# A change to a kernel

A Trainium2 kernel in raw Bass. Each change is traced through the code before it is run; then its result is given, and at the end why.

## The inputs

From the reference program:

~~~python
D_MODEL = 1024
BATCH = 1
SEQ = 512
DEPTH = 2
CHUNK = 64
N_A = max(1, DEPTH // 2)
N_B = DEPTH - N_A
GDN_HEADS = 8
GDN_HEAD_DIM = 128
GDN_WIDTH = GDN_HEADS * GDN_HEAD_DIM
CONV_WIDTH = 4
SB_HEADS = 16
SB_HEAD_DIM = 64
SB_WIDTH = SB_HEADS * SB_HEAD_DIM
Q_BLOCK = 128
EPS = 1e-6
DEPTH_2 = 1
HEAD_DIM = 64
MIX_WIDTH = D_MODEL
FOURIER_WIDTH = MIX_WIDTH // 2
ATTN_WIDTH = MIX_WIDTH - FOURIER_WIDTH
N_FOURIER_GROUPS = FOURIER_WIDTH // HEAD_DIM
N_SLOTS = ATTN_WIDTH // HEAD_DIM
DILATED_CONFIGS = ((128, 1), (512, 4), (2048, 16))
N_CFG = len(DILATED_CONFIGS)
N_ATTN_HEADS = N_SLOTS * N_CFG
QKV_WIDTH = N_ATTN_HEADS * HEAD_DIM
IN_WIDTH = 2 * FOURIER_WIDTH + 3 * QKV_WIDTH + ATTN_WIDTH
SPLIT_POINTS = tuple(int(p) for p in np.cumsum([FOURIER_WIDTH, FOURIER_WIDTH, QKV_WIDTH, QKV_WIDTH, QKV_WIDTH]))
NORM_EPS = 1e-6
MASK_VALUE = -1e30
_drawn_inputs = setup_inputs
def setup_inputs(seed=0):
    out = dict(first_inputs(seed))
    for name, value in second_inputs(seed + 1).items():
        if name != "x":
            out[name + "_2"] = value
    return out
def setup_inputs(seed=0):
    import zlib
    import numpy as np
    out = dict(_drawn_inputs(seed))
    spreads = {}
    factors = {'norm_g': 7.386,
     'b_ada': 2.792,
     'o_gain_a': 8.0,
     'kv_norm_g': 8.0,
     'b_ada_kv': 8.0,
     'k_gain': 8.0,
     'q_gain_b': 8.0,
     'norm_w_2': 6.51,
     'q_norm_w_2': 8.0,
     'k_norm_w_2': 8.0}
    for name, (base, spread) in spreads.items():
        noise = np.random.default_rng([zlib.crc32(name.encode()), seed]).standard_normal(out[name].shape)
        drawn = base * np.exp(spread * noise) if base else spread * noise
        out[name] = __import__('jax').numpy.asarray(drawn.astype(out[name].dtype))
    for name, factor in factors.items():
        out[name] = (out[name] * factor).astype(out[name].dtype)
    return out
~~~

## The kernel

This version passes the check below. Parts that the changes do not touch are left out, as marked.

~~~python
from contextlib import ExitStack
import numpy as np
import concourse.bass as bass
from concourse import mybir
F32 = mybir.dt.float32
F32R = mybir.dt.float32r
BF16 = mybir.dt.bfloat16
I32 = mybir.dt.int32
ALU = mybir.AluOpType
ACT = mybir.ActivationFunctionType
LN_EXP = "natural_log_exp_and_others"
SIGMOID = "sigmoid_and_others"
T, D = 512, 1024
KD = D // 128
NT = T // 128
HG, CH = 8, 64
# ... lines 17 to 24 left out
for _name, _n in (("ident", 128), ("band", 128), ("eps", 1), ("first32", 1), ("ones", 128), ("onesbd", 128), ("tri", 128), ("half0", 128), ("half1", 128),
# ... lines 26 to 31 left out
def constants():
# ... lines 33 to 38 left out
    put("ident", p == c)
# ... lines 40 to 85 left out
def mixer_stack(nc, x, c, norm_g, w_ada, b_ada, w_in_a, conv_w_a, a_log_a, dt_bias_a, o_gain_a, w_out_a,
# ... lines 87 to 89 left out
    with ctx:
# ... lines 91 to 112 left out
        ident, ones, onesbd, tri = C("ident"), C("ones"), C("onesbd"), C("tri")
# ... lines 114 to 138 left out
        with ExitStack() as scope:
            egt = sb("egt", [128, 2, 512], F32, scope)
            dec = sb("dec", [128, 2, 4, CH], F32, scope)
            ntm = sb("ntm", [128, 4, 4, CH], F32, scope)
# ... lines 143 to 148 left out
        with ExitStack() as A:
# ... lines 150 to 163 left out
            qkvT = sb("qkvT", [128, 24, T], F32, A)
# ... lines 165 to 244 left out
        ps = ctx.enter_context(nc.psum_tensor("ps", [128, 8, 512], F32))
        dense = [ps[:, b, :] for b in range(4)]
        XT, attnT = xa[:, :, :, 0, :], xa[:, :, :, 1, :]
        xr = qkvT[:, 16:24, :]
# ... lines 249 to 290 left out
        halves = [sum(kind == "t" for _, _, kind in blocks[:d]) for d in range(len(blocks))]
        def unit_used(eng, d, s):
            if blocks[d][2] == "ch":
                eng.wait_ge(dense_full, 4 * d + 2 * s + 2)
            elif s == 0:
                eng.wait_ge(half_done, halves[d] + 1)
# ... lines 297 to 309 left out
        EARLIER, LATER = slice(0, 256), slice(256, 512)
# ... lines 311 to 328 left out
        (v_tp, v_evac, k_tp, k_evac, g_bc, kkqk, eg_t, dm_done, dec_done, qd_done, attn_done, nt_done, xt1_done, xin_done,
         x_evac, yi_init, y_full, yi_done, xn_full, w_full, w_evac) = (sem(n) for n in (
             "v_tp", "v_evac", "k_tp", "k_evac", "g_bc", "kkqk", "eg_t", "dm_done", "dec_done", "qd_done", "attn_done",
# ... lines 332 to 341 left out
             "pv_full", "yb_done", "ybhi_done", "yblo_done", "v_shifted"))
        (fc_loaded, fourier_full, fourier_dve, pf_done, yf_done, va_zero, sco_full,
         sco_done, exp_done, pt_full, pt_done, wv_full, n_done, st_full, st_done, mixw_act, mixw_dve, pk_full, mixp_done,
         mixhi_done, mixlo_done, out2_done, stored) = (sem(n) for n in (
             "fc_loaded", "fourier_full", "fourier_dve", "pf_done", "yf_done", "va_zero", "sco_full", "sco_done", "exp_done", "pt_full", "pt_done", "wv_full", "n_done", "st_full",
             "st_done", "mixw_act", "mixw_dve", "pk_full", "mixp_done", "mixhi_done", "mixlo_done", "out2_done", "stored"))
        bf_ready, mixt_done, row_done, mod_full = (sem(n) for n in ("bf_ready", "mixt_done", "row_done", "mod_full"))
        bat_done, rb_kept, kd_evac, xt_init = (sem(n) for n in ("bat_done", "rb_kept", "kd_evac", "xt_init"))
        gated_sums, sta_full, sta_done, yf_step = (sem(n) for n in ("gated_sums", "sta_full", "sta_done", "yf_step"))
        os_done, mc_done, roots_moved = sem("os_done"), sem("mc_done"), sem("roots_moved")
        beta_done, xt_moved, xin_turned = sem("beta_done"), sem("xt_moved"), sem("xin_turned")
        x_tile = [sem(f"x_tile{i}") for i in range(NT)]
        xt_full_dve, xt_dve, rowsq_done, xr_done, mods_pair = (sem(n) for n in (
            "xt_full_dve", "xt_dve", "rowsq_done", "xr_done", "mods_pair"))
        part_full, part_root, part_u, part_hi, part_lo = (sem(n) for n in (
            "part_full", "part_root", "part_u", "part_hi", "part_lo"))
        picks_ready, last_silu = sem("picks_ready"), sem("last_silu")
        cz_done = sem("cz_done")
        v_moved = [sem(f"v_moved{s}") for s in range(2)]
        bias_loaded = [sem(f"bias_loaded{s}") for s in range(2)]
        v_inc = [32] * NT + [64] * (2 * NT)
        v_count = [sum(v_inc[n % 2:n:2]) for n in range(len(v_inc))]
        block = ctx.enter_context(nc.Block())
        def v_stage(n):
            return (pT2 if n in (6, 7) else yst if n in (2, 3, 10, 11) else vst)[:, n % 2, :]
        def heads(ap):
            return ap.rearrange("p (i h) -> p i h", h=HG)
        def shares():
            return gt[:, 7:9, :].rearrange("p a b -> p (a b)")
        def out_bank(b, t):
            return ps[:, t if b == 0 else (4, 6, 0, 1)[t], :]
        def tiles64(ap):
            return ap[:, 0:256].rearrange("p (i n) -> p i n", i=NT)
        def half_bank(bank, s):
            return ps[:, bank, 256 * s:256 * s + 256].rearrange("p (i n) -> p i n", i=NT)
        def both(bank):
            return ps[:, bank, :].rearrange("p (i n) -> p i n", i=2 * NT)
        def of_pair(ap, h):
            return ap[:, h:h + 2, :, :].rearrange("p h i n -> p (h i) n")
        def step(p, lv, s):
            return 10 * p + 2 * lv + s
        W_BANKS = ((6, 1), (3, 2))
        X_BANKS = (2, 6)
        FOLD_BANKS = (4, 5, 7, 6)
        def half_of(h, c):
            return c if h < HG // 2 else 1 - c
        def side(n):
            return slice(64 * n, 64 * n + 64)
        def step_beta(ap):
            return ap.rearrange("p (i c k) -> p i c k", i=NT, c=2)
        def v_bank(h):
            return 1 if h == 1 else 4
        def k_bank(h):
            return 2 if h == 1 else 5
        def g_bank(h):
            return 0 if h == 0 else 3
        ROUNDS = 3 * KD
        TURNED, VALUED, YB = 2, 3, 5
        def round_tiles(r):
            return (((3, 0),), ((2, 0),), ((1, 0), (0, 256)))[r % 3]
        def width(r):
            return 384 if r % 3 else 512
        def logits(r):
            return ps[:, 2 * (r % 2):2 * (r % 2) + 2, 0:width(r)]
        def of_round(ap, r):
            return ap[:, r % 3, 0:2 * width(r)].rearrange("p (e n) -> p e n", e=2)
        def turned(r):
            return (wt_even, wt_odd)[r % 2]
        def shared_out(r):
            return r % 3 in ()
        def shared_before(r):
            return sum(shared_out(n) for n in range(r))
        def even(ap, b):
            return ap.rearrange("p i (n two b) -> p i n two b", two=2, b=b)[:, :, :, 0, :]
        def odd(ap, b):
            return ap.rearrange("p i (n two b) -> p i n two b", two=2, b=b)[:, :, :, 1, :]
        @block.sync
        def _(sp):
# ... lines 420 to 426 left out
            def load(r, halves=(0, 1)):
                what, n = order[r]
                for s in halves:
# ... lines 430 to 490 left out
        def _(pool):
# ... lines 492 to 516 left out
            def masked_sums(p):
                for s in range(2):
                    h = 2 * p + s
                    if p:
                        pool.wait_ge(attn_done, h - 1)
                    pool.tensor_tensor(dec[:, s, :, :], C("decmask").unsqueeze(1).broadcast_to([128, NT, CH]),
                                       heads(gt[:, 7, :])[:, :, h].unsqueeze(2).broadcast_to([128, NT, CH]),
                                       ALU.subtract).then_inc(mc_done, 1)
            def decayed_queries(p):
                for s in range(2):
# ... lines 527 to 529 left out
                    pool.tensor_tensor(qkvT[:, h, :], qkvT[:, h, :], egt[:, s, :], ALU.mult).then_inc(qd_done, 1)
# ... lines 531 to 556 left out
            for t in range(NT):
                z = zs[:, t, :].rearrange("p (h n) -> p h n", h=HG)
                pool.tensor_tensor(z, z, ogain[:, :].unsqueeze(1).broadcast_to([128, HG, 128]),
                                   ALU.mult).then_inc(gz_done, 1)
            split_lo(D_OUTA, 0)
            pool.wait_ge(gate_act, 9)
            for j in range(1, 2 * NT):
                if j < 2 * NT - 1:
                    for g in range(2):
                        hs = slice(4 * g, 4 * g + 4)
                        pool.wait_ge(s_done, 2 * (j - 1) + g + 1)
                        decay = gt[:, 12 + half_of(4 * g, j % 2), 8 * (j // 2) + 4 * g:8 * (j // 2) + 4 * g + 4]
                        pool.tensor_tensor(Sgl[:, hs, :], Sst[:, hs, :], decay.unsqueeze(2).broadcast_to([128, 4, 128]),
                                           ALU.mult).then_inc(sg_done, 1)
                if j >= 3 and j % 2:
                    i = (j - 3) // 2
                    for g in range(2):
                        hs = slice(4 * g, 4 * g + 4)
                        pool.wait_ge(os_done, 2 * i + g + 1)
                        pool.tensor_tensor(osb[:, hs, :], osb[:, hs, :],
                                           zs[:, i, 512 * g:512 * g + 512].rearrange("p (h n) -> p h n", h=4),
                                           ALU.mult).then_inc(y_done, 1)
# ... lines 579 to 584 left out
            for d in range(D_OUTB + 1, len(blocks)):
                if d == D_OUT2 + 1:
# ... lines 587 to 591 left out
                    for grp, sums in ((0, qA), (1, qB)):
                        for hp in range(4):
# ... lines 594 to 597 left out
                            if grp:
                                pool.tensor_tensor(sums[:, hp, :].rearrange("p (r a) -> p r a", r=NCLS),
                                                   sums[:, hp, :].rearrange("p (r a) -> p r a", r=NCLS),
                                                   g.rearrange("p (a r) -> p r a", r=NCLS),
                                                   ALU.mult).then_inc(gated_sums, 1)
                            else:
                                pool.tensor_tensor(sums[:, hp, :], sums[:, hp, :], g, ALU.mult).then_inc(gated_sums, 1)
# ... lines 605 to 612 left out
        def _(act):
# ... lines 614 to 626 left out
            rowdma(rows[96:108, 1, :], q_norm_w_2.rearrange("(r two) d -> r (two d)", two=2))
            rowdma(rows[108:120, 1, :], k_norm_w_2.rearrange("(r two) d -> r (two d)", two=2))
# ... lines 629 to 714 left out
            def qkv_block(i, begun=False):
                for s in range(2):
# ... lines 717 to 720 left out
                    for j in (2 * s, 2 * s + 1):
                        act.wait_ge(conv_done, i * 4 + (j + 1))
                        A(qkvT[:, bass.ds(i * 4 + j, 1), :].rearrange("p a n -> p (a n)"), work4[:, j, :],
# ... lines 724 to 729 left out
            def qk_squares(*tiles):
                for t in tiles:
                    square(SQ_GDN + t, qkvT[:, t, :])
# ... lines 733 to 776 left out
            def head_rows(h):
                act.wait_ge(v_tp, h + 1)
                A(V[:, :, h, :], ps[:, v_bank(h), :].rearrange("p (i n) -> p i n", i=4), ACT.Copy).then_inc(v_evac, 1)
                act.wait_ge(k_evac, h + 1)
                for i in range(NT):
                    k = A(qkvT[:, 16 + h, 128 * i:128 * i + 128], ps[:, k_bank(h), 128 * i:128 * i + 128], ACT.Copy,
# ... lines 783 to 794 left out
            def head_decays(h):
                act.wait_ge(dm_done, h + 1)
                A(dec[:, h % 2, :, :], dec[:, h % 2, :, :], ACT.Exp).then_inc(dec_done, 1)
# ... lines 798 to 806 left out
            for p in range(HG // 2):
                for lv, b in enumerate(LEVELS):
                    for s in range(2):
# ... lines 810 to 812 left out
                        A(odd(XT[:, 2 * p + s, :, :], b), odd(half_bank(X_BANKS[s], 0), b), ACT.Copy).then_inc(x_evac, 1)
# ... lines 814 to 823 left out
                for s in range(2):
                    h = 2 * p + s
                    act.wait_ge(w_full, h + 1)
                    for n, bank in enumerate(W_BANKS[s]):
                        last = A(qkvT[:, 8 + h, :].rearrange("p (i c n) -> p i c n", c=2, n=CH)[:, :, half_of(h, n), :],
                                 half_bank(bank, 0), ACT.Copy, scale=-1.0)
# ... lines 830 to 1153 left out
        def _(dve):
            STT, TT, copy = dve.scalar_tensor_tensor, dve.tensor_tensor, dve.tensor_copy
            dve.wait_ge(cst_loaded, 16)
            copy(bandbf[:, 0, :], ident)
# ... lines 1158 to 1166 left out
            dve.tensor_scalar(qcol[:, 0:1], cols2[:, 121:122], 64.0 ** -0.5, None, ALU.mult).then_inc(bf_ready, 1)
            dve.tensor_scalar(qcol[:, 1:13], cols2[:, 96:108], 64.0 ** -0.5, None, ALU.mult).then_inc(bf_ready, 1)
            def x_rooted(k):
# ... lines 1170 to 1172 left out
                TT(xr[:, k, :], ps[:, 4, :], xT[:, k, :], ALU.mult).then_inc(xr_done, 1)
            def early_mods(p):
# ... lines 1175 to 1183 left out
                STT(amul[:, 0, 2 * p:2 * p + 2], mods[:, 8 + 2 * p:10 + 2 * p], 1.0, cols1[:, 8 + 2 * p:10 + 2 * p],
                    ALU.add, ALU.mult).then_inc(mods_pair, 1)
            def low_parts(p):
                dve.wait_ge(mods_pair, 2 * p + 2)
                for k in (2 * p, 2 * p + 1):
# ... lines 1189 to 1191 left out
                    dve.tensor_scalar(tmpu[:, k % 2, :], xr[:, k, :], amul[:, 0, k:k + 1], mods[:, k:k + 1],
                                      ALU.mult, ALU.add).then_inc(u_ready, 1)
# ... lines 1194 to 1212 left out
            def norm(n0, r, mul, shift, hi, lo):
                def low(k):
# ... lines 1215 to 1218 left out
                    else:
                        STT(lo[:, k, :], tmpu[:, k % 2, :], mods[:, shift + k:shift + k + 1],
                            hi[:, k, :].bitcast(F32), ALU.add, ALU.subtract).then_inc(hlo_ready, 1)
                for k in range(KD):
                    if n0 + k >= 2:
                        dve.wait_ge(hlo_ready, n0 + k - 1)
                    STT(tmpu[:, k % 2, :], xT[:, k, :], mul[:, k:k + 1], r,
                        ALU.mult, ALU.mult).then_inc(u_ready, 1)
# ... lines 1227 to 1229 left out
            def conv_tile(i, j):
# ... lines 1231 to 1234 left out
                dve.tensor_scalar(y, src, tap(3), None, ALU.mult).then_inc(conv_step, 1)
                for n in (1, 2):
                    dve.wait_ge(conv_step, i * 12 + (3 * j + n))
                    STT(y[:, n:], src[:, 0:T - n], tap(3 - n), y[:, n:], ALU.mult, ALU.add).then_inc(conv_step, 1)
                dve.wait_ge(conv_step, i * 12 + (3 * j + 3))
                STT(y[:, 3:], src[:, 0:T - 3], tap(0), y[:, 3:], ALU.mult, ALU.add).then_inc(conv_done, 1)
# ... lines 1241 to 1249 left out
            def lengths(t0, t1):
                for t in range(t0, t1):
                    dve.wait_ge(r_ready, G_GDN + t - t % 2 + 2)
                    here, there = side(t % 2), side(1 - t % 2)
                    copy(rbuf[there, (G_GDN + t) % 2, :], rbuf[here, (G_GDN + t) % 2, :]).then_inc(roots_moved, 1)
                    dve.wait_ge(roots_moved, t + 1)
                    STT(qkvT[:, t, :], qkvT[:, t, :], 128.0 ** -0.5 if t < HG else 1.0, rbuf[:, (G_GDN + t) % 2, :],
                        ALU.mult, ALU.mult).then_inc(qkn_done, 1)
# ... lines 1258 to 1261 left out
            for g in range(2):
                hs = slice(4 * g, 4 * g + 4)
# ... lines 1264 to 1272 left out
            STT(gt[:, 15, :], gt[:, 0, :], 0.0, gt[:, 4, :], ALU.max, ALU.add).then_inc(gate_dve, 1)
            dve.wait_ge(gate_dve, 3)
            STT(heads(gt[:, 5, :]), heads(gt[:, 15, :]), -1.0, gt[:, 14, 0:8].unsqueeze(1).broadcast_to([128, NT, HG]),
                ALU.mult, ALU.mult).then_inc(gate_dve, 1)
            dve.tensor_scalar(gt[:, 3, :], gt[:, 3, :], 1.0, None, ALU.add).then_inc(gate_dve, 1)
            dve.wait_ge(gate_dve, 5)
            dve.reciprocal(gt[:, 6, :], gt[:, 3, :]).then_inc(gate_dve, 1)
            dve.wait_ge(gate_dve, 6)
            dve.tensor_scalar(gt[:, 9, :], gt[:, 6, :], -1.0, None, ALU.mult).then_inc(gate_dve, 1)
            for c in range(2):
                for n in range(2):
                    g = 0 if n == c else 1
                    m = copy(step_beta(gt[side(n), 2, :])[:, :, c, :], heads(gt[side(n), 6, :])[:, :, 4 * g:4 * g + 4])
            m.then_inc(beta_done, 1)
            lengths(4, 8)
            dve.wait_ge(gate_pe, 4)
            copy(gt[:, 7, :], baps[:, 64:96]).then_inc(gate_dve, 1)
            dve.wait_ge(gate_dve, 8)
            TT(gt[:, 8, :], baps[:, 96:128], gt[:, 7, :], ALU.subtract).then_inc(gate_dve, 1)
            copy(gt[:, 12, :], baps[:, 128:160]).then_inc(gate_dve, 1)
            copy(gt[:, 13, :], baps[:, 160:192]).then_inc(gate_dve, 1)
            lengths(8, 16)
            def keys_scaled(h):
                dve.wait_ge(k_tp, h + 1)
                if h >= 4:
                    dve.wait_ge(w_full, h - 3)
                TT(kbg[:, h % 4, :, :], ps[:, k_bank(h), :].rearrange("p (i n) -> p i n", i=NT),
                   heads(gt[:, 10, :])[:, :, h].unsqueeze(2).broadcast_to([128, NT, 128]), ALU.mult).then_inc(k_evac, 1)
            def decay_exponents(h):
                dve.wait_ge(eg_t, h + 1)
                dve.wait_ge(mc_done, h + 1)
                for c in range(2):
                    rs = slice(64 * c, 64 * c + 64)
                    m = TT(dec[rs, h % 2, :, :],
                           ps[rs, g_bank(h), :].rearrange("p (i c n) -> p i c n", c=2, n=CH)[:, :, c, :],
                           dec[rs, h % 2, :, :], ALU.add)
                m.then_inc(dm_done, 1)
            def first_inverse(h):
                dve.wait_ge(dec_done, h + 1)
                dve.wait_ge(kkqk, h + 2 - h % 2)
                dve.wait_ge(gate_dve, 7)
                if h >= 4:
                    dve.wait_ge(y_full, 10 * (h // 2 - 1))
                for i in range(NT):
                    m = STT(ntm[:, h % 4, i, :], half_bank(4, h % 2)[:, i, :],
                            gt[:, 9, 8 * i + h:8 * i + h + 1], dec[:, h % 2, i, :], ALU.mult, ALU.mult)
                m.then_inc(nt_done, 1)
                dve.wait_ge(nt_done, h + 1)
                dve.wait_ge(xt_init, h + 1)
                dve.copy_predicated(x0[:, h % 4, :, :], C("m1t").bitcast(I32).unsqueeze(1).broadcast_to([128, NT, CH]),
                                    ntm[:, h % 4, :, :]).then_inc(xt1_done, 1)
            def scores_decayed(h):
                TT(attnT[:, h, :, :], half_bank(5, h % 2), dec[:, h % 2, :, :], ALU.mult).then_inc(attn_done, 1)
                dve.wait_ge(xt1_done, h + 1)
                dve.transpose(xin[:, h % 4, :, :], x0[:, h % 4, :, :]).then_inc(xin_done, 1)
            dve.wait_ge(gate_act, 9)
            for h in range(2):
                keys_scaled(h)
            for h in range(2):
                decay_exponents(h)
            for h in range(2):
                first_inverse(h)
                scores_decayed(h)
            for p in range(HG // 2):
                for lv, b in enumerate(LEVELS):
                    mask = C("lev")[:, 32 * lv:32 * lv + 32].bitcast(I32).rearrange("p (n b) -> p n b", b=b)
                    dve.wait_ge(yi_init, 5 * p + lv + 1)
                    for s in range(2):
                        dve.wait_ge(y_full, step(p, lv, s) + 1)
                        dve.copy_predicated(even(yib[:, (p + lv) % 2, 4 * s:4 * s + 4, :], b),
                                            mask.unsqueeze(1).broadcast_to([128, NT, 32 // b, b]),
                                            even(half_bank(s, 0), b)).then_inc(yi_done, 1)
                    if p < HG // 2 - 1:
                        if lv == 0:
                            keys_scaled(2 * p + 2)
                        elif lv == 1:
                            decay_exponents(2 * p + 2)
                            keys_scaled(2 * p + 3)
                        elif lv == 2:
                            decay_exponents(2 * p + 3)
                            first_inverse(2 * p + 2)
                        elif lv == 3:
                            scores_decayed(2 * p + 2)
                            first_inverse(2 * p + 3)
                        else:
                            scores_decayed(2 * p + 3)
                    if lv < 4:
                        for s in range(2):
                            dve.wait_ge(xn_full, step(p, lv, s) + 1)
                            dve.transpose(xin[:, (2 * p + s) % 4, :, :], half_bank(X_BANKS[s], 0)).then_inc(xin_turned, 1)
            dve.wait_ge(ada_done, 32)
            copy(arow[:, 0, :], modrow(2 * EARLY)).then_inc(row_done, 1)
# ... lines 1365 to 1367 left out
            def gated(i, g):
# ... lines 1369 to 1373 left out
                for k in range(4):
                    h = 4 * g + k
                    m = STT(osb[:, h, :], ps[:, 4 + g, 128 * k:128 * k + 128], nmx[:, 0, g, k:k + 1],
                            zs[:, i, 128 * h:128 * h + 128], ALU.mult, ALU.mult)
                m.then_inc(y_done, 1)
            def y_low(i, g):
                dve.wait_ge(yhi_done, 2 * i + g + 1)
                ys = (slice(None), slice(4 * g, 4 * g + 4), slice(128 * i, 128 * i + 128))
# ... lines 1382 to 1385 left out
            for j in range(2 * NT):
                i, c = divmod(j, 2)
                dve.wait_ge(vn_full, j + 1)
                TT(vnew[:, :, :], ps[:, c, :].rearrange("p (h n) -> p h n", h=4),
                   step_beta(gt[:, 2, :])[:, i, c, :].unsqueeze(2).broadcast_to([128, 4, 128]),
                   ALU.mult).then_inc(vn_done, 1)
                if j < 2 * NT - 1:
                    for g in range(2):
                        hs = slice(4 * g, 4 * g + 4)
# ... lines 1395 to 1410 left out
            STT(amul[:, 1, :], mods[:, 56:64], 1.0, cols1[:, 88:96], ALU.add, ALU.mult).then_inc(mods_ready, 1)
            STT(amul[:, 2, :], mods[:, 32:40], 1.0, cols1[:, 16:24], ALU.add, ALU.mult).then_inc(mods_ready, 1)
            def residual(d, n, gate, base):
                for j in range(4 if n % 8 == 0 else 3):
                    m = (n + j) % 8
                    dve.wait_ge(dense_full, 4 * d + j + 1)
                    STT(xT[:, m, :], dense[j], mods[:, gate + m:gate + m + 1], xT[:, m, :],
                        ALU.mult, ALU.add).then_inc(res_done, 1)
# ... lines 1419 to 1427 left out
            def own_low(d, half):
                whole, low = own_parts[d]
                cols = slice(1024 * half, 1024 * half + 1024)
# ... lines 1431 to 1435 left out
            def norm_parts(c, n0, d, gate, g, mul, shift, hi, lo):
                def last_residual(half, cols):
# ... lines 1438 to 1441 left out
                    STT(xT[:, 7, cols], last_bank(half)[:, cols], mods[:, gate + 7:gate + 8], xT[:, 7, cols],
                        ALU.mult, ALU.add).then_inc(res_done if half else part_u, 1)
                def scaled(half, cols, k):
# ... lines 1445 to 1451 left out
                    STT(tmpu[:, k % 2, cols], xT[:, k, cols], mul[:, k:k + 1], rbuf[:, g % 2, cols],
                        ALU.mult, ALU.mult).then_inc(u_ready if half else part_u, 1)
                def low(half, cols, k):
# ... lines 1455 to 1463 left out
                    else:
                        STT(lo[:, k, cols], tmpu[:, k % 2, cols], mods[:, shift + k:shift + k + 1], whole,
# ... lines 1466 to 1497 left out
            def gained(g, n, dst, gain):
                for j in range(4):
                    dve.wait_ge(r_ready, g + j + 1)
                    dve.wait_ge(kq_done, n + j + 1)
                    STT(dst(j), dst(j), gain(j), rbuf[:, (g + j) % 2, :], ALU.mult, ALU.mult).then_inc(kqn_done, 1)
# ... lines 1503 to 1517 left out
            def yb(kt):
# ... lines 1519 to 1525 left out
                TT(ybt[:, kt % 2, :], ps[:, 6 + kt % 2, :], zsT[:, kt, :], ALU.mult).then_inc(yb_done, 1)
# ... lines 1527 to 1530 left out
            def scans(r):
                dve.wait_ge(kept_done, r + 1)
                dve.wait_ge(taken_done, r + 1)
                for s in range(2):
                    for i, at in round_tiles(r):
                        a = width(r) * s + at
                        keys = slice(a + 128 * i + 126, a - 1 if a else None, -1)
                        last = dve.tensor_tensor_scan(taken[:, r % 3, keys], kept[:, r % 3, keys], taken[:, r % 3, keys],
                                                      0.0, ALU.mult, ALU.add)
# ... lines 1540 to 1545 left out
            for r in range(ROUNDS + TURNED):
# ... lines 1547 to 1554 left out
                if r == 3:
                    dve.wait_ge(last_silu, 1)
                    TT(zsT[:, KD - 1, :], zsT[:, KD - 1, :], ybt[:, 1, :], ALU.mult).then_inc(last_silu, 1)
# ... lines 1558 to 1569 left out
            for cc in range(2):
                for two in range(2):
                    half = slice(64 * two, 64 * two + 64)
                    copy(wbd[half, :, cc, half],
                         ps[half, 4 + cc, :].rearrange("p (q two d) -> p q two d", two=2, d=64)[:, :, two, :]
# ... lines 1575 to 1591 left out
            for q in range(4):
# ... lines 1593 to 1597 left out
                STT(evens, dfts[:, T:N_DFT], mid_t[:, q:q + 1], ps[:, 4 + q, 0:129], ALU.mult, ALU.add).then_inc(yf_step, 1)
# ... lines 1599 to 1606 left out
                TT(yf[:, q, :], yf[:, q, :], gf[:, q, :], ALU.mult).then_inc(yf_done, 1)
# ... lines 1608 to 1691 left out
            TT(gt[:, 3, :], gt[:, 1, :], stat(sme, 0), ALU.mult).then_inc(mixw_dve, 1)
            TT(gt[:, 4, :], gt[:, 2, :], stat(sme, 1), ALU.mult).then_inc(mixw_dve, 1)
# ... lines 1694 to 1698 left out
            for n in range(2):
                TT(shares().rearrange("p (t n h) -> p n t h", n=2, h=HS)[:, n, :, :],
                   gt[:, 1 + n, :].rearrange("p (t h) -> p t h", h=HS), gt[:, 6, :].rearrange("p (t h) -> p t h", h=HS),
                   ALU.mult).then_inc(mixw_dve, 1)
# ... lines 1703 to 1709 left out
            for hp in range(4):
# ... lines 1711 to 1714 left out
                TT(by_token(share[:, 0, :]), by_token(qA[:, hp, :]), by_class(ps[:, 7, :]), ALU.mult).then_inc(mixt_done, 1)
                dve.wait_ge(pk_full, 2 * hp + 2)
                TT(share[:, 1, :], qB[:, hp, :], ps[:, 5, :], ALU.mult).then_inc(mixt_done, 1)
# ... lines 1718 to 1730 left out
        def _(pe):
# ... lines 1732 to 1777 left out
            def products_ch(d, s, m, h):
                hi, lo = parts_ch(d, s)
                cols = slice(128 * m, 128 * m + 128)
                return three(dense[2 * s + m], [((hi[:, k, cols], lo[:, k, cols]), (h[0][:, k, :], h[1][:, k, :]))
                                                for k in range(KD)])
            def products_t(s, t, h):
                hi, lo = unit(whi, s, "t"), unit(wlo, s, "t")
                ts = slice(128 * t, 128 * t + 128)
                return three(dense[t], [((h[0][:, 4 * s + k, ts], h[1][:, 4 * s + k, ts]), (hi[:, k, :], lo[:, k, :]))
# ... lines 1787 to 1911 left out
            def head_sums(n, g):
                pe.wait_ge(sq_ready, n + 2)
                pe.wait_ge(ss_read, g)
                up, down = slice(0, 64), slice(64, 128)
# ... lines 1916 to 1924 left out
            for i in range(NT):
                pe.wait_ge(x_tile[i], 16)
                for n in range(2):
                    if i >= 2:
                        pe.wait_ge((xt_act, xt_dve)[n], i - 1)
                    for k in range(4):
                        last = pe.transpose(x_bank(i, n)[:, k, :], xnat[:, i, 512 * n + 128 * k:512 * n + 128 * k + 128],
                                            ident)
                    last.then_inc((xt_full_act, xt_full_dve)[n], 1)
            pe.wait_ge(rows_loaded, 16 * 13)
            pe.transpose(ps[:, 4, 0:104], rows[0:104, 0, :], ident[0:104, 0:104]).then_inc(cols_full, 1)
            pe.transpose(ps[:, 5, 0:122], rows[0:122, 1, :], ident[0:122, 0:122]).then_inc(cols_full, 1)
            pe.wait_ge(cols_ready, 2)
            pe.wait_ge(rowsq_done, NT + 2)
            for i in range(NT):
                last = mm(ps[:, 4, 128 * i:128 * i + 128], row_root[:, i:i + 1].broadcast_to([128, 128]), ident,
# ... lines 1941 to 1996 left out
                if tiles[0] >= 4:
                    pe.wait_ge(ss_read, g - 2)
                for k in range(2):
                    last = mm(gdn_bank(g)[64 * k:64 * k + 64, :], ones[:, 0:64], work4[:, (n + k) % 4, :],
                              start=True, stop=True)
                last.then_inc(sq_used, 2)
            dense_unit(D_Z, 0, hA)
            pe.wait_ge(cst_loaded, 32)
            gdn_sums(0, 1)
            pe.wait_ge(wba_split, 2)
            three(ps[0:16, 6, :], [((wba_hi[:, k, :], wba_lo[:, k, :]), (hA_hi[:, k, :], hA_lo[:, k, :]))
                                   for k in range(KD)]).then_inc(ba_full, 1)
            gdn_sums(2, 3)
            pe.wait_ge(bat_done, 1)
            for i in range(NT):
                pe.transpose(baps[:, 16 * i:16 * i + 16], bat[:, 128 * i:128 * i + 128], ident[0:16, 0:16])
                for n in range(2):
                    last = mm(baps[side(n), 192 + 16 * i:208 + 16 * i],
                              bat[:, 128 * i + 64 - 64 * n:128 * i + 128 - 64 * n], ident[0:16, 0:16],
                              start=True, stop=True)
            last.then_inc(ba_full, 1)
            dense_unit(D_Z, 1, hA, lambda t: gdn_sums(*((4, 5), (6, 7), ())[t]))
            pe.wait_ge(gate_dve, 4)
            for n, m in enumerate((tri, onesbd, C("half0"), C("half1"))):
                mm(baps[:, 64 + 32 * n:96 + 32 * n], m, gt[:, 5, :], start=True, stop=True).then_inc(gate_pe, 1)
            dense_unit(D_Z + 1, 0, hA, lambda t: gdn_sums(*((), (8, 9), (10, 11))[t]))
            dense_unit(D_Z + 1, 1, hA, lambda t: gdn_sums(*((12, 13), (14, 15), ())[t]))
            TILES = [(i, c) for i in range(NT) for c in range(2)]
            def block64(bank, s, i, c):
                return ps[64 * c:64 * c + 64, bank, 256 * s + CH * i:256 * s + CH * i + CH]
            fill = [(a, s, half) for a in range(4, 16) for s in range(2) for half in range(2)]
            def filler(halves):
                for _ in range(min(halves, len(fill))):
                    late_half(*fill.pop(0))
            def tokens_down(bank, t, exchanged):
                for i in range(NT):
                    if not exchanged:
                        last = pe.transpose(ps[:, bank, 128 * i:128 * i + 128], qkvT[:, t, 128 * i:128 * i + 128], ident)
                        continue
                    for n in range(2):
                        last = mm(ps[side(n), bank, 128 * i:128 * i + 128],
                                  qkvT[:, t, 128 * i + 64 - 64 * n:128 * i + 128 - 64 * n], ident, start=True, stop=True)
                return last
            def head_turned(h):
                if h == 0:
                    pe.wait_ge(ss_read, G_B)
                elif h == 1:
                    pe.wait_ge(zs_done, 7)
                elif h % 2:
                    pe.wait_ge(v_evac, h)
                elif h == 2:
                    pe.wait_ge(nt_done, 2)
                    pe.wait_ge(v_evac, 1)
                else:
                    pe.wait_ge(nt_done, h)
                tokens_down(v_bank(h), 16 + h, h >= HG // 2).then_inc(v_tp, 1)
                pe.wait_ge(qkn_done, HG + h + 1)
                if h >= 2:
                    if h % 2:
                        pe.wait_ge(k_evac, h)
                        pe.wait_ge(kd_evac, h)
                    else:
                        pe.wait_ge(attn_done, h)
                tokens_down(k_bank(h), 8 + h, h >= HG // 2).then_inc(k_tp, 1)
            def head_gates(h):
                if h == 0:
                    pe.wait_ge(zs_done, 5)
                elif h == 1:
                    pe.wait_ge(zs_done, 8)
                else:
                    pe.wait_ge(eg_t, h)
                    pe.wait_ge(dm_done, h)
                    if h >= 4:
                        pe.wait_ge(w_evac, h - 2 - h % 2)
                for i in range(NT):
                    last = mm(ps[:, g_bank(h), 128 * i:128 * i + 128],
                              gt[:, 5, 8 * i + h:8 * i + h + 1].broadcast_to([128, 128]), tri, start=True, stop=True)
                last.then_inc(g_bc, 1)
            def keys_keys(h):
                if h % 2 == 0:
                    pe.wait_ge(v_evac, 1 if h == 0 else h + 2)
                for i, c in TILES:
                    ts = slice(128 * i + 64 * c, 128 * i + 64 * c + 64)
                    mm(block64(4, h % 2, i, half_of(h, c)), qkvT[:, 8 + h, ts], qkvT[:, 8 + h, ts], start=True, stop=True)
            def keys_queries(h):
                if h % 2 == 0:
                    pe.wait_ge(k_evac, h + 2)
                    pe.wait_ge(kd_evac, h + 2)
                for i, c in TILES:
                    ts = slice(128 * i + 64 * c, 128 * i + 64 * c + 64)
                    last = mm(block64(5, h % 2, i, half_of(h, c)), qkvT[:, 8 + h, ts], qkvT[:, h, ts], start=True, stop=True)
                last.then_inc(kkqk, 1)
            for h in range(2):
                head_turned(h)
                head_gates(h)
            for h in range(2):
                keys_keys(h)
            filler(3)
            for h in range(2):
                keys_queries(h)
            filler(5)
            for p in range(HG // 2):
                nxt = 2 * p + 2 if p < HG // 2 - 1 else None
                for lv, b in enumerate(LEVELS):
                    if lv == 0:
                        if p == 0:
                            pe.wait_ge(eg_t, 1)
                            pe.wait_ge(dm_done, 1)
                    for s in range(2):
                        if lv == 0:
                            pe.wait_ge(xin_done, 2 * p + s + 1)
                            if s and p:
                                pe.wait_ge(w_evac, 2 * p - 1)
                            elif s:
                                pe.wait_ge(v_evac, 2)
                        else:
                            pe.wait_ge(xin_turned, 8 * p + 2 * (lv - 1) + s + 1)
                        for i, n in TILES:
                            last = mm(block64(s, 0, i, n), ntm[side(n), (2 * p + s) % 4, i, :],
                                      xin[side(n), (2 * p + s) % 4, i, :], start=True, stop=True)
                        last.then_inc(y_full, 1)
                    if nxt is not None and lv < 2:
                        head_turned(nxt + lv)
                        head_gates(nxt + lv)
                    elif nxt is not None and lv == 2:
                        for h in (nxt, nxt + 1):
                            keys_keys(h)
                        for h in (nxt, nxt + 1):
                            keys_queries(h)
                    else:
                        filler(1)
                    if lv == 0:
                        if p:
                            pe.wait_ge(w_evac, 2 * p)
                        else:
                            pe.wait_ge(kd_evac, 2)
                            pe.wait_ge(gate_dve, 11)
                    for s in range(2):
                        pe.wait_ge(yi_done, step(p, lv, s) + 1)
                        if lv == 0:
                            pe.wait_ge(xt_moved, 2 * p + s + 1)
                        else:
                            pe.wait_ge(x_evac, step(p, lv - 1, s) + 1)
                        for i, n in TILES:
                            last = mm(block64(X_BANKS[s], 0, i, n), yib[side(n), (p + lv) % 2, 4 * s + i, :],
                                      XT[side(n), 2 * p + s, i, :], start=True, stop=True)
                        last.then_inc(xn_full, 1)
                    filler(2 if lv == 4 or nxt is not None and lv < 3 else 1)
                for s in range(2):
                    h = 2 * p + s
                    pe.wait_ge(x_evac, step(p, 4, 1) + 1)
                    if h == 0:
                        pe.wait_ge(gate_dve, 11)
                    elif s == 0:
                        pe.wait_ge(w_evac, 2 * p)
                    for i, n in TILES:
                        for to in range(2):
                            last = mm(ps[side(to), W_BANKS[s][n], CH * i:CH * i + CH],
                                      kbg[side(n), h % 4, i, side(to)], XT[side(n), h, i, :], start=True, stop=True)
                    last.then_inc(w_full, 1)
            filler(len(fill))
            late_columns()
            pe.wait_ge(x_evac, 10 * (HG // 2))
            pe.wait_ge(w_evac, HG)
            pe.wait_ge(qd_done, HG)
            pe.wait_ge(attn_done, HG)
            pe.wait_ge(mods_ready, 1)
            def y_transposes(i, g):
# ... lines 2165 to 2168 left out
                for k in range(4):
                    last = pe.transpose(ps[:, 6 + g, 128 * k:128 * k + 128], osb[:, 4 * g + k, :], ident if g else C("swap"))
                last.then_inc(y_tp, 1)
            def chunk_values(i, c):
                for k in range(4):
                    for n in range(2):
                        h = k if n == c else 4 + k
                        last = mm(ps[side(n), c, 128 * k:128 * k + 128], XT[side(n), h, i, :], V[side(n), i, h, :],
# ... lines 2177 to 2189 left out
            for j in range(2 * NT):
                i, c = divmod(j, 2)
                cs128 = slice(128 * i + 64 * c, 128 * i + 64 * c + 64)
                rs = [side(half_of(4 * g, c)) for g in range(2)]
                other = [side(1 - half_of(4 * g, c)) for g in range(2)]
                if j == 0:
                    chunk_values(0, 0).then_inc(vn_full, 1)
                else:
                    for g in range(2):
# ... lines 2199 to 2201 left out
                        for k in range(4):
                            h = 4 * g + k
                            mm(ps[other[g], 4 + g, 128 * k:128 * k + 128], qkvT[:, h, cs128], Sst[:, h, :],
                               start=k == 0, stop=False, skip_group_check=True)
                            last = mm(ps[rs[g], c, 128 * k:128 * k + 128], qkvT[:, 8 + h, cs128], Sst[:, h, :],
# ... lines 2207 to 2218 left out
                if j < 2 * NT - 1:
                    for k in range(4):
                        for g in range(2):
                            last = mm(ps[:, 2 + g, 128 * k:128 * k + 128],
                                      qkvT[rs[g], 16 + 4 * g + k, 128 * i:128 * i + 128], vnew[rs[g], k, :],
# ... lines 2224 to 2226 left out
                for k in range(4):
                    for g in range(2):
                        last = mm(ps[other[g], 4 + g, 128 * k:128 * k + 128], attnT[rs[g], 4 * g + k, i, :],
# ... lines 2230 to 2242 left out
            def first_out_a():
                hi, lo = unit(whi, 0, "ch"), unit(wlo, 0, "ch")
                for g in range(2):
                    pe.wait_ge(yhi_done, 2 * NT - 1 + g)
                    for k in range(4 * g, 4 * g + 4):
                        for m in range(2):
                            cols = slice(128 * m, 128 * m + 128)
# ... lines 2250 to 2300 left out
            def scores(r):
# ... lines 2302 to 2306 left out
                for i, at in round_tiles(r):
                    for e in range(2):
                        mm(logits(r)[:, e, at:at + 128 * i + 128], qTb[side(e), kt, 128 * i:128 * i + 128],
                           kTb[side(e), kt, 0:128 * i + 128], start=at == 0, stop=True, skip_group_check=True)
# ... lines 2311 to 2315 left out
            def turns(r):
# ... lines 2317 to 2321 left out
                for e in range(2):
                    for b in range(width(r) // 128):
                        at = width(r) * e + 128 * b
                        last = pe.transpose(ps[:, 4 + e, 128 * b:128 * b + 128], taken[:, r % 3, at:at + 128], ident)
                last.then_inc(turned_full, 1)
            def valued(r):
# ... lines 2328 to 2335 left out
                for i, at in round_tiles(r):
                    for j in range(i + 1):
                        for e in range(2):
                            n = 2 * kt + e
                            last = mm(ps[side(e), 6 + kt % 2, 128 * i:128 * i + 128], Vb[:, j, 64 * n:64 * n + 64],
# ... lines 2341 to 2343 left out
            def first_out_b(ks):
# ... lines 2345 to 2348 left out
                for k in ks:
                    pe.wait_ge(yblo_done, k + 1)
                    for m in range(2):
                        cols = slice(128 * m, 128 * m + 128)
# ... lines 2353 to 2393 left out
            for q in range(4):
                for g, cols in enumerate((slice(0, 129), slice(129, 257), slice(257, 384), slice(384, 512))):
# ... lines 2396 to 2408 left out
            def window(grp, beside):
                pe.wait_ge(kqn_done, 24 + 16 * grp)
                def pair_scores(m):
                    for n in (2 * m, 2 * m + 1):
                        hp, t = divmod(n, 4)
                        ts = slice(128 * t, 128 * t + 128)
                        for e in range(2):
                            rs, bank = slice(64 * e, 64 * e + 64), ps[:, 4 + e, 256 * (n % 2):256 * (n % 2) + 256]
                            if n % 2 == 0 and (n or grp):
                                pe.wait_ge(sco_done, 32 * grp + 2 * n - 2 + e + 1)
                            if grp == 0:
                                lo, hi = max(0, 128 * t - 64), min(T, 128 * t + 192)
                                at = lo - (128 * t - 64)
                                last = mm(bank[:, at:at + hi - lo], qA[rs, hp, ts], kA[rs, hp, lo:hi],
                                          start=n % 2 == 0, stop=True, skip_group_check=True)
                            else:
                                for cfg in range(2):
                                    last = mm(bank[:, 128 * cfg:128 * cfg + 128], qB[rs, 4 * cfg + hp, ts],
                                              kB[rs, 4 * cfg + hp, ts], start=n % 2 == 0 and cfg == 0, stop=True,
# ... lines 2428 to 2430 left out
                def transposes(n):
# ... lines 2432 to 2434 left out
                    for k in range(4):
                        last = pe.transpose(ps[:, 6, 128 * k:128 * k + 128], p2[:, n % 2, 128 * k:128 * k + 128],
                                            ident)
# ... lines 2438 to 2489 left out
            for n, x in enumerate((nmx, sme)):
# ... lines 2491 to 2494 left out
                for t in range(NT):
                    last = pe.transpose(ps[0:8, 6 + n, 128 * t:128 * t + 128], x[:, 0, t, :], ident)
# ... lines 2497 to 2500 left out
            for n in range(2):
                for t in range(NT):
                    last = pe.transpose(ps[:, 6, 32 * n + 8 * t:32 * n + 8 * t + 8], pT2[0:8, n, 128 * t:128 * t + 128],
                                        ident[0:8, 0:8])
# ... lines 2505 to 2516 left out
            def residual(b, t, start=False):
                for c in range(4):
                    last = mm(out_bank(b, t)[:, 128 * c:128 * c + 128], xT[:, 4 * b + c, 128 * t:128 * t + 128], ident,
# ... lines 2520 to 2556 left out
            def spread(hp):
                for n, bank in enumerate((7, 5)):
                    if hp:
                        pe.wait_ge(mixt_done, 2 * hp - 1 + n)
                    mm(ps[:, bank, :], picks[:, n, hp, :], st_hi[:, :], start=True, stop=False)
                    mm(ps[:, bank, :], picks[:, n, hp, :], st_lo[:, :], start=False, stop=True).then_inc(pk_full, 1)
            def mixed_rows(k, ts):
                hi, lo = unit(whi, 1, "t"), unit(wlo, 1, "t")
                pe.wait_ge(mixlo_done, 4 + k + 1)
                for t in ts:
                    cols = slice(128 * t, 128 * t + 128)
# ... lines 2568 to 2575 left out
            for t in range(NT):
                last = pe.transpose(ps[0:16, 5, 128 * t:128 * t + 128], shares()[:, 16 * t:16 * t + 16], ident)
# ... lines 2578 to 2600 left out
            for t in range(NT):
                cols = slice(128 * t, 128 * t + 128)
# ... lines 2603 to 2625 left out
~~~

## The check

Each version is built for the chip and then run in the instruction-level simulator with its race detector on. The run must end, and the outputs must be finite and agree with the reference within bounds. A version can fail by a data race, a semaphore race, a deadlock, NaN or inf, wrong values, a read of memory that it has not written, or a refusal by the build. The simulator fills memory that was never written with NaN and refuses most reads of bytes that still belong to an earlier tile. The race detector takes semaphore waits and drains, with what follows from them, as order. Queue order serves between TensorE's matmuls and transposes, except in the row-tile case below; on another engine it does not order a compute instruction's write after an earlier compute instruction's read, whatever the distance. It also counts as data races, when nothing orders them, two engines on one PSUM bank and 32-partition quadrant, reads included; two matmuls from different row tiles of one tiling mode into one bank and quadrant; and two Pool instructions in which different Q7 cores both read or both write the same 16 partitions, the cores being counted from each operand's start partition. A wait on an engine's compute instruction covers its earlier compute instructions. Most reads of SBUF or PSUM bytes last written under another tensor's name are refused, padding included.

## Change 1, to the kernel above

~~~diff
--- before.py
+++ after.py
@@ -2033,9 +2033,8 @@
                     if not exchanged:
                         last = pe.transpose(ps[:, bank, 128 * i:128 * i + 128], qkvT[:, t, 128 * i:128 * i + 128], ident)
                         continue
-                    for n in range(2):
-                        last = mm(ps[side(n), bank, 128 * i:128 * i + 128],
-                                  qkvT[:, t, 128 * i + 64 - 64 * n:128 * i + 128 - 64 * n], ident, start=True, stop=True)
+                    halves = qkvT[:, t, 128 * i:128 * i + 128].rearrange("p (n c) -> p n c", n=2)[:, ::-1, :]
+                    last = pe.transpose(ps[:, bank, 128 * i:128 * i + 128], halves, ident)
                 return last
             def head_turned(h):
                 if h == 0:
~~~

### Trace

1. Inventory. There is one hunk, in `tokens_down`, on the exchanged path only (`h >= HG // 2`). Two `mm` calls per `i`, each with 64 stationary columns and output partitions `side(n)`, become one `pe.transpose` into `ps[:, bank, 128*i:128*i+128]`. Its input is a view `halves` of shape [128, 2, 64], taken from `qkvT[:, t, 128*i:128*i+128]` with the middle dim reversed. Banks are `v_bank(h)` = 4 and `k_bank(h)` = 5 for h of 4 to 7. Semaphores `v_tp` and `k_tp` still ride on `last`.

2. Does the reversed view give the same rows? Old, i=0: n=0 takes columns 64..127 and writes partitions 0..63; n=1 takes columns 0..63 and writes partitions 64..127. New: index n of the view runs 1, 0, so the column order is 64..127, then 0..63. A transpose is `in.T @ identity`, so output row 0 is column 64, row 63 is column 127, row 64 is column 0 and row 127 is column 63. For i=3 the base is 384: rows 0..63 hold columns 448..511 and rows 64..127 hold 384..447, against old slices 448:512 and 384:448. The values agree element by element, and the output columns (features) come through `ident` unpermuted in both forms.

3. Is the view legal as a TensorE operand? Dim 0 is still the 128 partitions, stepping one row. The later dims are [-64, 2] and [1, 64], starting at element 128*i+64 of tile t. They remain within the row: lowest 128*i, highest 128*i+127. The Trainium skill's SBUF page takes partitions from dim 0 alone and treats later dims as element steps inside the partition, which this obeys. Reversed slices already occur in the kernel (`keys = slice(a + 128 * i + 126, ..., -1)`), though on a Vector operand. The TensorE page gives a negative column step as allowed even for fast weight load, which fp32 does not use, and a 3D pattern for DoubleRow weights. The Trainium skill does not say whether the transpose builder insists on a two-dim input. Free size is 128 either way, so the full array is used; this is the residual doubt.

4. Data type and PSUM form. `qkvT`, `ps` and the identity's other uses are F32, and the branch above runs the same transpose with a plain slice: `pe.transpose(ps[:, bank, ...], qkvT[:, t, ...], ident)`. A four-byte transpose is outside the pairing rule for 1- and 2-byte elements. Output is 128 fp32 columns, so 512 bytes; four of them fill one 2 KiB bank exactly.

5. Could clearing `has_written` hurt a group? The old matmuls used `start=True` over both halves, covering all four quadrants of the same bank across the two calls. Later writers `keys_keys` (bank 4) and `keys_queries` (bank 5) start afresh with `start=True, stop=True`. No accumulation group straddles the transposes.

6. Ordering, with numbers. For h=4, bank 4 is written after `pe.wait_ge(nt_done, 4)`, so `first_inverse(3)` has finished reading it; bank 5 after `pe.wait_ge(attn_done, 4)`, so `scores_decayed(3)` has finished. For h=5 the waits are `v_evac` 5, `k_evac` 5 and `kd_evac` 5. For h=7 they are 7, 7 and 7. None was inside the removed loop. The readers, `act.wait_ge(v_tp, h + 1)` and `dve.wait_ge(k_tp, h + 1)`, wait on the increment of the i=3 transpose; TensorE matmuls complete in program order, so i=0..2 are covered.

7. Input readiness: the key tile 8+h is read after `pe.wait_ge(qkn_done, HG + h + 1)`, giving 13 at h=4 and 16 at h=7. The same bytes are read as before, only in one instruction. The value tile 16+h is also the same range. Activation later overwrites `qkvT[:, 16 + h, ...]` only after `k_evac`, which follows `k_tp`, after the value transposes in TensorE order.

8. Names and tiles: `halves` is also an outer list used in `unit_used` (`halves[d] + 1`), and `filler` has a parameter of that name. The assignment is local to `tokens_down`, which never reads the outer list, so both remain intact. The transpose uses all 128 rows and all 128 columns, so there are no row tiles to collide; the old form also had one row tile with two column tiles.

9. Weighing. Values, bounds, waits and bank use all come out unchanged. The riskiest new access is the reversed three-dim stationary read; its range is closed by `qkvT[:, t, 128 * i:128 * i + 128]`, and its order by step 2. A builder refusal of a 3D transpose input is the only failure left open, with no printed line to support it. The forecast is a pass.

Verdict before the run: it passes the check (chance of passing: 70 in 100).

### Result

The version was refused by the build.

~~~text
AssertionError: matmul: the stationary operand (lhsT) lowers to [[12288, 128], [-64, 2], [1, 64]], which must be a [K, M] pattern with exactly one free dimension (got 3 dims including the partition dim); slice or rearrange lhsT so its free dims merge (the compiler back end: "RHS AP can only have one free dimension")
  line 1730, in mixer_stack: @block.tensor
  line 2118, in _: head_turned(nxt + lv)
  line 2051, in head_turned: tokens_down(v_bank(h), 16 + h, h >= HG // 2).then_inc(v_tp, 1)
  line 2037, in tokens_down: last = pe.transpose(ps[:, bank, 128 * i:128 * i + 128], halves, ident)
~~~

## Why change 1 failed

Another version passed the same check. Against the failing version (the hunks that bear on the fault; 5 others are left out):

~~~diff
--- before.py
+++ after.py
@@ -2033,8 +2037,9 @@
                     if not exchanged:
                         last = pe.transpose(ps[:, bank, 128 * i:128 * i + 128], qkvT[:, t, 128 * i:128 * i + 128], ident)
                         continue
-                    halves = qkvT[:, t, 128 * i:128 * i + 128].rearrange("p (n c) -> p n c", n=2)[:, ::-1, :]
-                    last = pe.transpose(ps[:, bank, 128 * i:128 * i + 128], halves, ident)
+                    for n in range(2):
+                        last = mm(ps[side(n), bank, 128 * i:128 * i + 128],
+                                  qkvT[:, t, 128 * i + 64 - 64 * n:128 * i + 128 - 64 * n], ident, start=True, stop=True)
                 return last
             def head_turned(h):
                 if h == 0:
~~~

The fault is the shape of one operand. In `pe.transpose(..., halves, ident)` the data is the stationary operand: the TensorE page gives a transpose as `out = in.T @ identity`, and the message calls it lhsT. The new `halves`, split with `n=2` and reversed by `[:, ::-1, :]`, lowers to `[[12288, 128], [-64, 2], [1, 64]]`. The first pair is the partition dim: 24 tiles of 512 columns make a row of 12288. Two free dims remain.

They cannot merge. Without the reversal, steps 64 and 1 with an inner count of 64 collapse to `[1, 128]`; with -64 no single step visits columns 64 to 127 and then 0 to 63.

The rule that decides, exactly one free dimension for lhsT, comes from the message. The SBUF page's general account of an operand as several step/count pairs does not state this narrower limit.

The exchanged branch is first reached at `head_turned(nxt + lv)` with p = 1, lv = 0, so h = 4; the refused call is its value transpose into `v_bank(h)`, bank 4.

The repair restores the `for n in range(2)` loop. Each `mm` takes a plain 64-column slice as lhsT, one free dim, and the exchange is done by the output's `side(n)`. That cures the fault: the refused pattern no longer exists.

On a chip. The build refuses this version, so no program exists and nothing reaches a chip.

The trace in hindsight. Step 3 went wrong. It asked whether the view is legal and answered from rules about other things: partitions coming from dim 0, the range within the row, a reversed `keys` slice on the Vector engine, the fast-weight-load step range and the fp8 DoubleRow pattern. None says that an ordinary fp32 stationary operand may have two free dims. Step 9 named the refusal as the only failure left open, then set it aside for having "no printed line to support it".

Printed code gave a hint. The stationary operands whose slices are shown in full, such as `xnat[:, i, 512 * n + 128 * k:512 * n + 128 * k + 128]`, `kbg[side(n), h % 4, i, side(to)]` and `gt[:, 5, 8 * i + h:8 * i + h + 1].broadcast_to([128, 128])`, each have one free dim, and the removed loop spent two matmuls to keep it so. Step 3 had already lowered `halves` to steps -64 and 1; asking whether they merge would have shown that it alone does not.

The value mapping in step 2 and the semaphore counts in steps 6 and 7 recount correctly.

To carry over. When a change feeds a rearranged view to a matmul's lhsT (DoubleRow weights aside) or to a TensorE transpose's input, lower it to step/count pairs and check that its free dims merge into one. A view that stays inside the row and names the right elements can still be refused as a stationary operand.
